# A change to a kernel

A Trainium2 kernel in raw Bass. Each change is traced through the code before it is run; then its result is given, and at the end why.

## The inputs

From the reference program:

~~~python
D_MODEL = 1024
BATCH = 1
SEQ = 512
DEPTH = 1
N_META = 16
BLOCK = 128
META_PAD = BLOCK - N_META
RET_HEADS = 4
RET_DK = D_MODEL // 8
RET_DV = D_MODEL // 4
DIFF_HEADS = 8
DIFF_HD = D_MODEL // 16
DIFF_VD = 2 * DIFF_HD
CONV_WIDTH = D_MODEL
CONV_K = 3
N_BRANCH = 3
BRANCH_W = D_MODEL
D_FF = 4 * D_MODEL
EPS = 1e-6
NEG_INF = -1e30
IN_WIDTHS = (RET_HEADS * RET_DK, RET_HEADS * RET_DK, RET_HEADS * RET_DV, RET_HEADS * RET_DV,
             2 * DIFF_HEADS * DIFF_HD, 2 * DIFF_HEADS * DIFF_HD, DIFF_HEADS * DIFF_VD,
             CONV_WIDTH, CONV_WIDTH, CONV_WIDTH, N_BRANCH * D_MODEL)
D_IN = sum(IN_WIDTHS)
CHUNK = 64
Q_BLOCK = 128
SB_HEADS = 8
SB_HEAD_DIM = 64
GLA_HEADS = 4
GLA_HEAD_DK = 128
GLA_HEAD_DV = 256
GATE_RANK = 16
GATE_TAU = 16.0
D_FF_2 = 2816
CONV_W = 3
N_BRANCHES = 2
SB_WIDTH = SB_HEADS * SB_HEAD_DIM
GLA_K_WIDTH = GLA_HEADS * GLA_HEAD_DK
GLA_V_WIDTH = GLA_HEADS * GLA_HEAD_DV
_drawn_inputs = setup_inputs
def setup_inputs(seed=0):
    out = dict(first_inputs(seed))
    for name, value in second_inputs(seed + 1).items():
        if name != "x":
            out[name + "_2"] = value
    return out
def setup_inputs(seed=0):
    import zlib
    import numpy as np
    out = dict(_drawn_inputs(seed))
    spreads = {}
    factors = {'diff_subln_w': 4.377,
     'gla_head_norm_2': 5.211,
     'norm_mix_post_2': 3.504,
     'norm_ffn_pre_2': 3.202,
     'conv_b_2': 5.115,
     'norm_ffn_post_2': 4.911}
    for name, (base, spread) in spreads.items():
        noise = np.random.default_rng([zlib.crc32(name.encode()), seed]).standard_normal(out[name].shape)
        drawn = base * np.exp(spread * noise) if base else spread * noise
        out[name] = __import__('jax').numpy.asarray(drawn.astype(out[name].dtype))
    for name, factor in factors.items():
        out[name] = (out[name] * factor).astype(out[name].dtype)
    return out
~~~

## The kernel

This version passes the check below. Parts that the changes do not touch are left out, as marked.

~~~python
from contextlib import ExitStack, contextmanager
from functools import partial
import numpy as np
import concourse.bass as bass
from concourse import mybir
F32 = mybir.dt.float32
F32R = mybir.dt.float32r
BF16 = mybir.dt.bfloat16
ALU = mybir.AluOpType
ACT = mybir.ActivationFunctionType
AX = mybir.AxisListType.X
P = 128
D = 1024
KC = D // P
NM = 16
SEQ = 512
T = NM + SEQ
HALF = T // 2
EPS = 1e-6
RH, RDV = 4, 256
# ... lines 21 to 28 left out
SIGMOID, LN_EXP, GELU, SILU = 2, 6, 11, 18
# ... lines 30 to 45 left out
START = {}
for _name, _n in PHASES:
    START[_name] = sum(p[1] for p in PHASES[:len(START)])
NSTRIP = sum(p[1] for p in PHASES)
def pos(base, k=0, i=0, step=2):
    return base + k + step * i, (base + k) // 2 + (step // 2) * i, (base + k) % 2
def flat(ap):
    return ap.rearrange("p a t -> p (a t)")
class Link:
    def __init__(self, eng, sem):
        self.eng, self.sem, self.base, self.n = eng, sem, 0, 0
# ... lines 57 to 61 left out
    def loop(self, first, count, per):
        before = self.base + self.n
# ... lines 64 to 67 left out
        self.base, self.n = before + (count - first) * per, 0
def first_then_loop(eng, count, body):
    body(0)
    with eng.Fori(1, count) as i:
        body(i)
# ... lines 73 to 79 stand in the diff
            return ctx.enter_context(nc.sbuf_tensor(name, shape, dt))
        def sem(name):
            return ctx.enter_context(nc.semaphore(name))
        def shared(name, shape):
            with nc.sbuf_tensor(name, shape, F32) as plain:
                pass
            return plain, sb(name + "_r", shape, F32R)
        xh, xl = sb("xh", [P, KC, T], F32R), sb("xl", [P, KC, T], F32R)
        bh, bl = sb("bh", [P, KC, T], F32R), sb("bl", [P, KC, T], F32R)
        wraw = sb("wraw", [P, 2, KC, P])
        wh, wl = sb("wh", [P, 2, KC, P], F32R), sb("wl", [P, 2, KC, P], F32R)
        qq, qqr = shared("qq", [P, KC, T])
# ... lines 92 to 98 stand in the diff
        rsq = sb("rsq", [P, T])
        wfw = sb("wfw", [P, KC])
        cst = sb("cst", [P, 4, P])
# ... lines 102 to 111 left out
        ps = ctx.enter_context(nc.psum_tensor("ps", [P, 8, 512], F32))
        BW, TH = 4 * P, SEQ // 2
        areas, gate_areas = ([flat(r)[:, 0:7 * BW].rearrange("p (b n) -> p b n", b=7) for r in two_of]
                             for two_of in ((qq, kk), (vt, res)))
        A11, A12, A21, A22, S4, S1, S2 = range(7)
        S3 = A21
# ... lines 118 to 129 stand in the diff
        SBW = SBA + SBB + SBC
        kkf = flat(kk)
        sbt = [kkf[:, SBW * e:SBW * e + SBW] for e in range(2)]
        sbr = [flat(kkr)[:, SBW * e:SBW * e + SBW] for e in range(2)]
# ... lines 134 to 170 left out
        hi_done, lo_done = sem("hi_done"), sem("lo_done")
        mm_done = sem("mm_done")
        evicted = [sem("evicted0"), sem("evicted1")]
        in_ready, op_ready = sem("in_ready"), sem("op_ready")
# ... lines 175 to 182 left out
        sig_done, rsilu_done = sem("sig_done"), sem("rsilu_done")
        meta_scaled, meta_hi = sem("meta_scaled"), sem("meta_hi")
        r1_ready, s2_ready, r2_ready = sem("r1_ready"), sem("s2_ready"), sem("r2_ready")
        ln_done, root_ready = sem("ln_done"), sem("root_ready")
        hf_ready, hf_hi = sem("hf_ready"), sem("hf_hi")
        st_sums, st_hi, st_lo, st_mm, st_copied = (sem(n) for n in ("st_sums", "st_hi", "st_lo", "st_mm", "st_copied"))
# ... lines 189 to 194 stand in the diff
        rz_ready, rs_masked, ro_ready, ro_copied = (sem(n) for n in ("rz_ready", "rs_masked", "ro_ready", "ro_copied"))
        centred, rsq_added, rsum_done, r_scaled = (sem(n) for n in ("centred", "rsq_added", "rsum_done", "r_scaled"))
# ... lines 197 to 201 left out
        mrg_ready, mrg_sum = sem("mrg_ready"), sem("mrg_sum")
# ... lines 203 to 228 left out
        def slot_ap(slot, n):
            return ps[:, 2 * slot, :] if n == SEQ else ps[:, 2 * slot:2 * slot + 2, 0:HALF]
        def row(ap, n):
            return ap[:, NM:T] if n == SEQ else two(ap)
# ... lines 233 to 284 left out
        def by_token(r, t):
            return flat(r)[:, D * t:D * t + D]
        def by_bank(r, t, h):
            return flat(r)[:, D * t + SEQ * h:D * t + SEQ * h + SEQ]
        post_row, scr_rows = vt[:, 4, :], flat(res)
# ... lines 290 to 306 stand in the diff
        def st_bank(which):
            return ps[:, {"x": 4, "e": 5, "b": 6, "a": 7}[which], 0:TH]
        N_ROOTS = 1 + RH + DH + 1
# ... lines 310 to 312 left out
        def _(sp):
            def load(n, slot):
                sp.dma_start(wraw[:, slot], weights[bass.ds(n, 1)].rearrange("a p k n -> p (a k) n"))\
                    .then_inc(w_loaded[slot], 16)
            def strip_pairs(first, end):
                if first < end:
                    with sp.Fori(first, end) as i:
                        for k in range(2):
                            sp.wait_ge(lo_done, 2 * i + k - 1)
                            load(2 * i + k, k)
            for q in range(4):
                sp.dma_start(res[:, 2 * q:2 * q + 2], x_t[:, 2 * q:2 * q + 2]).then_inc(x_in[q], 16)
# ... lines 325 to 327 left out
            def load_area(q, n0):
                for k in range(2):
                    sp.dma_start(st_area(q)[:, 2 * k:2 * k + 2, :].rearrange("p b n -> p (b n)"),
                                 weights[n0 + k].rearrange("p k n -> p (k n)")).then_inc(st_in[q % 2][k], 16)
            gates = gate_pairs()
            strip_pairs(1, 9)
# ... lines 334 to 346 stand in the diff
                    strip_pairs(done, n0 // 2 - ahead)
                    sp.wait_ge(lo_done, n0 - 2 * ahead - (1 if ahead else 2))
                    load_area(q, n0)
                    strip_pairs(n0 // 2 - ahead, n0 // 2)
                    done = n0 // 2 + 1
            strip_pairs(done, n_strips // 2)
            if n_strips % 2:
                sp.wait_ge(lo_done, n_strips - 2)
                load(n_strips - 1, 0)
            for t in range(4):
                for h in range(2):
                    if t == 3 and h == 1:
                        continue
                    sp.wait_ge(out_ready[h], t + 1)
                    sp.dma_start(out[:, t, SEQ * h:SEQ * h + SEQ], by_bank(qq, t, h)).then_inc(stored, 16)
            sp.wait_ge(stored, 128)
        @block.scalar
        def _(act):
            link = Link(act, act_self)
            n_hi = n_sq = n_root = n_added = 0
            n_elsewhere = 0
            def table_set(number):
                act.add_instruction(mybir.InstLoadActFuncSet(name=nc.get_next_instruction_name(),
                                                             engine=mybir.EngineType.Activation,
                                                             act_func_set_id=number))
            def split_hi(n, half, slot):
                act.wait_ge(w_loaded[slot], 16 * half + (16 - 16 * n_elsewhere))
                if not (isinstance(n, int) and n < 2):
                    act.wait_ge(mm_done, n - 1)
                nc.scalar.activation(wh[:, slot], wraw[:, slot], ACT.Copy).then_inc(hi_done, 1)
            def begin(n_half_slot, next_one):
                split_hi(*next_one)
                act.wait_ge(mm_done, n_half_slot[0] + 1)
            def hi_of(dst, src, scale=1.0):
                nc.scalar.activation(dst, src, ACT.Copy, scale=scale).then_inc(hf_hi, 1)
            def root(dst, src, scale, power=-0.5):
                nonlocal n_root
                n_root += 1
                nc.scalar.activation(dst, src, ACT.Ln, bias=small[:, 0:1], scale=scale).then_inc(ln_done, 1)
                act.wait_ge(ln_done, n_root)
                nc.scalar.activation(dst, dst, ACT.Exp, scale=power).then_inc(root_ready, 1)
# ... lines 388 to 403 left out
            for c in range(KC):
                nc.scalar.activation(qq[:, c, :], res[:, c, :], ACT.Square).then_inc(row_squared, 1)
# ... lines 406 to 411 left out
            def t_high(parts, k, n):
                act.wait_ge(t_made, n)
                nc.scalar.activation(parts[0][:, k, :], t_raw_row, ACT.Copy).then_inc(t_hi, 1)
            def st_split_hi(q, n0, b):
                if b < 2:
                    act.wait_ge(st_in[q % 2][b], 16 * (q // 2) + 16)
                if b:
                    act.wait_ge(st_sums, 3 * q + b)
                if b == 3:
                    act.wait_ge(st_mm, 5 * q + 1)
                elif q < GATE_PAIRS:
                    if b or q:
                        act.wait_ge(mm_done, n0 - 2 + b)
                elif st_place(q):
                    act.wait_ge(*((st_mm, 5 * q - 2), (st_mm, 5 * q), (mm_done, n0))[b])
                elif b:
                    act.wait_ge(mm_done, n0 - 2 + b)
                src = st_blocks(q, b)
                nc.scalar.activation(st_w[0][st_slot(q, b)][:, 0:src.shape[-1]], src, ACT.Copy)\
                    .then_inc(hi_done if b % 2 else st_hi, 1)
# ... lines 432 to 439 stand in the diff
            def conv_strips(i):
                for j in range(2):
# ... lines 442 to 460 left out
                    hi_of(flat(bh[:, bass.ds(2 * i + j, 1), NM:T]), hf[:, j, NM:T])
            for i in range(KC // 2):
# ... lines 463 to 480 stand in the diff
                        split_hi(*pos(B, j + 1, i))
            def splits_and_root(B, src, n, dst, early=False):
                nonlocal n_sq, n_added
# ... lines 484 to 486 left out
                for c in range(KC):
                    number, half, slot = pos(B, c)
                    if c >= 3:
                        act.wait_ge(sq_added, n_added + c - 2)
                    if c == KC - 1:
                        act.wait_ge(mm_done, number + 1)
                        nc.scalar.activation(row(tmp[:, c % 2], n), slot_ap(slot, n), ACT.Square).then_inc(sq_ready, 1)
                        continue
                    act.wait_ge(evicted[slot], half + 1)
# ... lines 496 to 505 left out
            def parts_of_rows(B, parts):
                split_hi(*pos(B, 1))
                split_hi(*pos(B, 2))
                for c in range(KC):
                    _, half, slot = pos(B, c)
                    act.wait_ge(evicted[slot], half + 1)
                    parts(c)
                    if c + 2 < KC:
# ... lines 514 to 523 stand in the diff
                    st_copy(q, "a", "b", 3, 1)
                    n_elsewhere += 1
                    for k in range(2):
                        n, half, slot = pos(n0, 2 + k)
# ... lines 528 to 544 stand in the diff
                    split_hi(n, n // 2, n % 2)
                h, step = divmod(i - 4, 4)
                if step == 1 and 0 <= h < RH:
# ... lines 548 to 555 left out
                if step >= 2 and 0 <= h < RH:
                    v = step - 2
                    act.wait_ge(ro_ready, 2 * h + v + 1)
                    if h and v == 0:
# ... lines 560 to 565 stand in the diff
                    if w >= 2:
                        act.wait_ge(r_scaled, 2 * (w - 1))
                    root(xrows[:, 2 + w % 2, NM:T], ps[:, 7, :], 1.0 / RDV)
                    if w == RH - 1:
                        table_set(SILU)
                for c in ret_silu.get(i, ()):
                    n = RSTRIP + 4 * RH + c
                    act.wait_ge(evicted[n % 2], n // 2 + 1)
                    nc.scalar.activation(qq[:, c, NM:T], qq[:, c, NM:T], ACT.Silu).then_inc(rsilu_done, 1)
                for c in ret_parts.get(i, ()):
# ... lines 576 to 582 stand in the diff
                    split_hi(n, n // 2, n % 2)
                if 2 <= i < N_DIFF + 2:
# ... lines 585 to 614 left out
                if step == 1 and 0 <= h < DH:
# ... lines 616 to 618 left out
                    nc.scalar.activation(vt[0:NM, 4, P * h:P * h + P], ps[0:NM, 5, 2 * P:3 * P], ACT.Copy).then_inc(vt_done, 1)
                h, step = divmod(i - 5, 3)
                if step == 0 and 0 <= h < DH:
                    act.wait_ge(do_ready, h + 1)
                    if h >= 2:
                        act.wait_ge(op_ready, 2 * KC + h - 1)
                    nc.scalar.activation(dout[h % 2], ps[:, 6, :], ACT.Copy)
                    nc.scalar.activation(dsq[h % 2], ps[:, 6, :], ACT.Square).then_inc(do_squared, 1)
                    if h == DH - 1:
                        act.dma_start(res[:], x_t).then_inc(res_in, 16)
# ... lines 629 to 640 left out
            for c in range(KC + 1):
                if c < KC:
                    nc.scalar.activation(kk[:, c, NM:T], kk[:, c, NM:T], ACT.Sigmoid).then_inc(dg_ready, 1)
# ... lines 644 to 658 left out
            def st_down(g):
                pairs = st_pairs(g)
# ... lines 661 to 669 left out
            for g in range(4):
                B = START[f"ffn{g}up"]
                woven = g < ST_GROUPS
                def up_strips(i):
                    for j in range(2):
                        p0, p1 = pos(B, j, i), pos(B, j + 1, i)
# ... lines 676 to 683 left out
                        row_ = xh[:, i + 4 * j, NM:T] if woven else flat(xh[:, bass.ds(2 * i + j, 1), NM:T])
# ... lines 685 to 943 left out
            for t in (1, 0):
                if t == 1:
                    act.wait_ge(banks_opened, 1)
                else:
                    _, half, slot = pos(START["glu2down"], 1)
# ... lines 949 to 969 left out
        def _(dve):
# ... lines 971 to 973 left out
            def split_lo(n, half, slot):
                dve.wait_ge(hi_done, n + 1)
                nc.vector.tensor_tensor(wl[:, slot], wraw[:, slot], wh[:, slot].bitcast(F32), ALU.subtract)\
                    .then_inc(lo_done, 1)
            def begin(this, next_one):
                split_lo(*next_one)
                dve.wait_ge(mm_done, this[0] + 1)
# ... lines 981 to 998 left out
            def scaled_by_root(dst, src, n):
                return nc.vector.tensor_tensor(dst, src, row(rsq, n), ALU.mult)
# ... lines 1001 to 1038 left out
            def st_split_lo(q, n0, b):
                dve.wait_ge(*((st_hi, 2 * q + 1), (hi_done, n0 + 1), (st_hi, 2 * q + 2), (hi_done, n0 + 2))[b])
                src, slot = st_blocks(q, b), st_slot(q, b)
                n = src.shape[-1]
                nc.vector.tensor_tensor(st_w[1][slot][:, 0:n], src, st_w[0][slot][:, 0:n].bitcast(F32), ALU.subtract)\
                    .then_inc(lo_done if b % 2 else st_lo, 1)
# ... lines 1045 to 1047 left out
            def conv_strips(i):
                for j in range(2):
                    p = [pos(B, 3 * j + k, i, 6) for k in range(4)]
                    first = i == 0 and j == 0
# ... lines 1052 to 1073 left out
                    else:
                        for b in range(2):
                            st_split_lo(*gate_pairs()[0], b)
                        dve.wait_ge(mm_done, p[2][0] + 1)
                    nc.vector.tensor_tensor(y, ps[:, 6, :] if first else slot_ap(p[2][2], SEQ), y, ALU.mult).then_inc(evicted[p[2][2]], 1)
# ... lines 1079 to 1082 left out
                    if 0 <= k < 4:
                        dve.wait_ge(tx_ready, 2 * k + 2)
                        if k:
                            dve.wait_ge(t_lo, k)
# ... lines 1087 to 1097 left out
            n_sig = 0
            def summed_strips(B, n, take):
# ... lines 1100 to 1107 left out
                for c in range(KC):
# ... lines 1109 to 1112 left out
                    dve.wait_ge(mm_done, p[0] + 1)
                    if c == KC - 1:
                        dve.wait_ge(sq_ready, n_sq + KC)
                    take(c, slot_ap(p[2], n)).then_inc(evicted[p[2]], 1)
# ... lines 1117 to 1120 left out
            def finished_rows(B, src, w, dst, rows, done):
                tok = slice(NM, T)
                for c in range(KC + 1):
# ... lines 1124 to 1128 left out
                    if c:
                        d = c - 1
                        low_part(dst[1][:, d, tok], src[:, d, tok], w(d), dst[0][:, d, tok], n_hi + c)
# ... lines 1132 to 1162 stand in the diff
                    nc.vector.tensor_tensor(e_row, st_bank("e"), r2, ALU.mult).then_inc(evicted[0], 1)
                    st_split_lo(q, n0, 3)
                    dve.wait_ge(st_mm, 5 * q + 4)
                    nc.vector.tensor_tensor(gate2[:, 0, 0:TH], st_bank("x"), r1, ALU.mult).then_inc(evicted[1], 1)
                    split_lo(*pos(n0, 2))
                    dve.wait_ge(st_mm, 5 * q + 5)
                    nc.vector.tensor_tensor(gate2[:, 1, TH:SEQ], st_bank("a"), r2, ALU.mult).then_inc(st_third, 1)
                    dve.wait_ge(evicted[0], n0 // 2 + 1)
                    dve.wait_ge(st_third, q + 1)
                    nc.vector.tensor_tensor(gate2[:, 1, TH:SEQ], gate2[:, 1, TH:SEQ], e_row, ALU.add)
                    split_lo(*pos(n0, 3))
                    dve.wait_ge(mm_done, n0 + 2)
                    link(nc.vector.tensor_tensor(gate2[:, 0, TH:SEQ], st_bank("b"), r2, ALU.mult))
# ... lines 1176 to 1196 stand in the diff
                dve.wait_ge(mm_done, n + 1)
                if h >= RH:
                    ins = scaled_by_root(qq[:, j - 4 * RH, NM:T], ret_ap(j), SEQ)
# ... lines 1200 to 1209 left out
            def masked_scores(h):
# ... lines 1211 to 1213 left out
                for t in range(5):
# ... lines 1215 to 1218 left out
                    dst = at[:, t, q0:SEQ] if t < 4 else atm[0:NM, 0:NM]
                    m_ = tbl[h % 2][:, NM:T] if t == 0 else tbl[h % 2][:, 0:L] if t < 4 else tbl[h % 2][0:NM, 0:NM]
                    nc.vector.tensor_tensor(dst, scores_ap(t), m_, ALU.mult).then_inc(rs_masked, 1)
# ... lines 1222 to 1231 left out
            for i in range(N_RET + 3):
# ... lines 1233 to 1252 left out
                for c in ret_gated.get(i, ()):
                    dve.wait_ge(rsilu_done, c + 1)
                    dve.wait_ge(r_scaled, c + 1)
                    nc.vector.tensor_tensor(qq[:, c, NM:T], qq[:, c, NM:T], kk[:, c, NM:T], ALU.mult).then_inc(hf_ready, 1)
                for c in ret_parts.get(i, ()):
# ... lines 1258 to 1264 stand in the diff
                dve.wait_ge(mm_done, n + 1)
                if h >= DH:
                    ins = scaled_by_root(kk[:, j - N_DIFF, NM:T], diff_ap(j), SEQ)
# ... lines 1268 to 1276 left out
            for i in range(-3, N_DIFF + 6):
# ... lines 1278 to 1312 left out
                if 0 < i <= N_DIFF:
# ... lines 1314 to 1322 left out
                    for e, (b, off) in enumerate(blocks):
                        p2 = prob[w % 2][1][:, off:off + NM + P * (b + 1)]
# ... lines 1325 to 1345 left out
            def gated_sum(B, gates, done, n, dst):
                tok = slice(T - n, T)
                for c in range(KC + 1):
                    if c < KC:
                        p0 = pos(B, c)
# ... lines 1351 to 1366 left out
            def st_down(g):
                B, pairs = START[f"ffn{g}down"], st_pairs(g)
# ... lines 1369 to 1404 left out
            for g in range(4):
                B = START[f"ffn{g}up"]
                woven = g < ST_GROUPS
                def up_strips(i):
                    for j in range(2):
                        p0 = pos(B, j, i)
# ... lines 1411 to 1464 left out
            def sb_evict(j):
# ... lines 1466 to 1468 left out
                dst = two(sb_target(j))
# ... lines 1470 to 1541 left out
            for m in range(4):
                p0 = pos(START["sb_proj"], m)
# ... lines 1544 to 1554 left out
            p0 = pos(START["gla_lr"])
# ... lines 1556 to 1802 left out
        def _(pe):
            n_sq = n_added = 0
            def strip(p, src, n, chunks=range(KC), ready=None, alone=False, between={},
                      bank=None, free=False):
                number, half, slot = p
                hi, lo = (xh, xl) if src == "x" else (bh, bl)
                pe.wait_ge(lo_done if ready is not None else hi_done, number + 1)
                if not free and not (isinstance(half, int) and half == 0) and not (isinstance(number, int) and number == 2):
                    pe.wait_ge(evicted[slot], half)
                if bank is None:
                    bank = 2 * slot if not alone else number % 2 if n == SEQ else 0
                rows = [(slice(NM, T), ps[:, bank, :])] if n == SEQ else \
                    [(slice(HALF * k, HALF * k + HALF), ps[:, bank + k, 0:HALF]) for k in range(2)]
                passes = ((wh, hi), (wh, lo), (wl, hi))
                steps = [(c, *p) for c in chunks for p in passes] if ready is not None else \
                    [(c, *p) for p in passes for c in chunks]
                for k, (c, w, a) in enumerate(steps):
                    if ready is None and w is wl and c == chunks[0]:
                        pe.wait_ge(lo_done, number + 1)
                    elif ready is not None and w is wh and a is hi:
                        pe.wait_ge(ready[0], ready[1] + chunks.index(c) + 1)
                    for tok, o in rows:
                        last = nc.tensor.matmul(o, w[:, slot, c, :], a[:, c, tok], start=(k == 0),
                                                stop=(k == len(steps) - 1))
                    if (k + 1) % 3 == 0 and k // 3 in between:
                        between[k // 3]()
                last.then_inc(mm_done, 1)
# ... lines 1830 to 1881 left out
            def first_strip():
                for c in range(KC):
                    if c == 0:
                        pe.wait_ge(first_lo, 1)
                    elif c == 2:
                        pe.wait_ge(lo_done, 1)
# ... lines 1888 to 1893 left out
                last.then_inc(mm_done, 1)
# ... lines 1895 to 1918 left out
            for k in range(1, 6):
                strip(pos(B, k), "x", SEQ if k % 3 == 2 else T, between={7: first_sums} if k == 1 else {},
                      bank=6 if k == 2 else None)
# ... lines 1922 to 1933 stand in the diff
                for w, a in ((w_hi, acts[0]), (w_hi, acts[1]), (w_lo, acts[0])):
                    if w is w_lo and block == 0:
                        pe.wait_ge(*((st_lo, 2 * q + 1), (lo_done, n0 + 1), (st_lo, 2 * q + 2), (lo_done, n0 + 2))[b])
# ... lines 1937 to 1943 left out
            def st_pair(q, n0, parts, n_t):
                def t_sum(t):
                    return tuple((lambda c, r=r: r[:, c, TH * t:TH * t + TH]) for r in parts)
                pe.wait_ge(st_hi, 2 * q + 1)
                if q > GATE_PAIRS and st_place(q):
                    pe.wait_ge(evicted[1], n0 // 2)
                elif 0 < q < GATE_PAIRS:
                    pe.wait_ge(evicted[1], n0 // 2 - 1)
                st_product(q, n0, "x", 0, 0, quarter(0, FIRST), first=True).then_inc(st_mm, 1)
                pe.wait_ge(hi_done, n0 + 1)
                pe.wait_ge(t_lo, n_t)
                st_product(q, n0, "e", 1, 0, t_sum(T1), first=True).then_inc(st_mm, 1)
                pe.wait_ge(st_copied, 2 * q + 1)
                st_product(q, n0, "a", 1, 1, t_sum(T2)).then_inc(st_mm, 1)
                pe.wait_ge(st_hi, 2 * q + 2)
                st_product(q, n0, "x", 2, 0, quarter(4, FIRST)).then_inc(st_mm, 1)
                pe.wait_ge(st_copied, 2 * q + 2)
                st_product(q, n0, "a", 2, 1, t_sum(T3)).then_inc(st_mm, 1)
                pe.wait_ge(hi_done, n0 + 2)
                pe.wait_ge(lo_done, n0 + 2)
                st_product(q, n0, "b", 3, 1, quarter(4, SECOND)).then_inc(mm_done, 1)
                pe.wait_ge(st_third, q + 1)
                st_product(q, n0, "a", 3, 0, t_sum(T4)).then_inc(mm_done, 1)
            def open_banks(rows=bh):
                for z in (6, 7):
                    last = nc.tensor.matmul(ps[:, z, :], rows[:, 0, NM:NM + P], rows[:, 0, NM:T], start=True, stop=True)
                last.then_inc(st_open, 1)
# ... lines 1971 to 1988 left out
            def turn_ret_values(h):
# ... lines 1990 to 1992 left out
                for v in range(2):
                    for kb in range(4):
                        nc.tensor.transpose(ps[:, 2 + v, P * kb:P * kb + P], tmp[:, v, P * kb:P * kb + P], ident)
                    nc.tensor.transpose(ps[0:NM, 4, P * v:P * v + P], tmp[:, v, SEQ:T], ident).then_inc(vtr_done, 1)
# ... lines 1997 to 2006 left out
            def ret_sums(h):
                pe.wait_ge(rsq_added, h + 1)
                if h:
                    pe.wait_ge(root_ready, 1 + h)
                nc.tensor.matmul(ps[:, 7, :], ones, xrows[:, 0, NM:T], start=True, stop=True).then_inc(rsum_done, 1)
            for i in range(N_RET):
# ... lines 2013 to 2019 left out
                if step >= 2 and 0 <= h < RH:
                    products(h, step - 2)
                n = RSTRIP + i
# ... lines 2023 to 2029 stand in the diff
                    for n in (DSTRIP + 3 * h, DSTRIP + 3 * h + 1):
                        pe.wait_ge(evicted[n % 2], n // 2 + 1)
# ... lines 2032 to 2054 left out
            def diff_products(h):
                pe.wait_ge(dt_copied, 3 * h + 3)
                if h:
                    pe.wait_ge(root_ready, 1 + RH + h)
# ... lines 2059 to 2244 left out
            p0 = pos(START["gla_lr"])
# ... lines 2246 to 2358 left out
            def chunk_products(g, c, n_g, tiles, w, a, halves_of=(0, 1)):
                slot = (START[f"glu{g}down"] + c) % 2
                for t in tiles:
                    for h in halves_of:
                        first = c == 0 and w is wh and a is bh and g < 2
# ... lines 2364 to 2367 left out
            def token_major_product(g, n_g, done):
                B = START[f"glu{g}down"]
                passes = ((wh, bh), (wh, bl), (wl, bh))
                if g == 2:
                    _, half, slot = pos(B, 0)
                    pe.wait_ge(evicted[slot], half)
# ... lines 2374 to 2377 left out
                for c in range(n_g - n_last):
                    pe.wait_ge(hi_done, B + c + 1)
                    pe.wait_ge(op_ready, done + c + 1)
                    for pair in ((2, 3), (0, 1)):
# ... lines 2382 to 2385 left out
                        elif c == 0 and pair == (0, 1):
                            for _, half, slot in (pos(B, 0), pos(B, 1)):
                                pe.wait_ge(evicted[slot], half)
                            if g == 2:
                                pe.wait_ge(tile_seeded, 4)
                        for w, a in passes:
                            if w is wl and pair == (2, 3):
                                pe.wait_ge(lo_done, B + c + 1)
                            last = chunk_products(g, c, n_g, pair, w, a)
                    last.then_inc(mm_done, 1)
                c = n_g - 1
                if n_last == 2:
                    pe.wait_ge(lo_done, B + c)
                    pe.wait_ge(op_ready, done + c)
# ... lines 2400 to 2402 left out
                pe.wait_ge(lo_done, B + n_g)
                pe.wait_ge(op_ready, done + n_g)
                for t in range(4):
# ... lines 2406 to 2411 left out
                    else:
                        for w, a in passes:
                            last = chunk_products(g, c, n_g, (t,), w, a)
                        last.then_inc(tile_done if t < 3 else mm_done, 1)
            done = 8 * KC + SBP
# ... lines 2417 to 2422 stand in the diff
                    strip(pos(B, 3), "x", SEQ, bank=2 * pos(B, 3)[2] + 1, free=True, between={2: glu_sums})
                    for k in range(4):
# ... lines 2425 to 2437 left out
        def _(pool):
            def weight_sums(q):
                r = st_area(q)
                for k in range(2):
                    pool.wait_ge(st_in[q % 2][k], 16 * (q // 2) + 16)
                nc.gpsimd.tensor_tensor(r[:, S1, :], r[:, A21, :], r[:, A22, :], ALU.add).then_inc(st_first, 1)
                pool.wait_ge(st_first, q + 1)
                nc.gpsimd.tensor_tensor(r[:, S2, :], r[:, S1, :], r[:, A11, :], ALU.subtract).then_inc(st_sums, 1)
                nc.gpsimd.tensor_tensor(r[:, S3, :], r[:, A11, :], r[:, A21, :], ALU.subtract).then_inc(st_sums, 1)
                pool.wait_ge(st_sums, 3 * q + 1)
                nc.gpsimd.tensor_tensor(r[:, S4, :], r[:, A12, :], r[:, S2, :], ALU.subtract).then_inc(st_sums, 1)
            for q, _ in gate_pairs():
                weight_sums(q)
            for h in range(RH + DH):
# ... lines 2452 to 2457 stand in the diff
                elif h > RH + 1:
                    pool.wait_ge(ds_ready, 3 * (h - RH - 1))
# ... lines 2460 to 2488 left out
            for t in range(3):
# ... lines 2490 to 2492 left out
                nc.gpsimd.tensor_tensor(q, q, by_bank(kk, t, 1), ALU.add).then_inc(out_ready[1], 1)
# ... lines 2494 to 2497 left out
def weight_strips(a):
    w = a["w_in"][0]
    rq, rk, rv, rg, dq, dk, dv, cb, cc, cx, gates = (0, 512, 1024, 2048, 3072, 4096, 5120, 6144, 7168, 8192, 9216)
    s = []
    def tiles(w, first, n):
        return strips_of(w, range(first, first + P * n, P))
    def woven(*lists):
        return [x for group in zip(*lists) for x in group]
    s += woven(tiles(w, cc, 8), tiles(w, cx, 8), tiles(w, cb, 8))
    gated, branch = tiles(w, gates + 2 * D, 8), tiles(a["w_branch"][0, 2], 0, 8)
    for k in range(0, 8, 2):
        s += gated[k:k + 2] + branch[k:k + 2]
# ... lines 2510 to 2516 stand in the diff
    for g in range(4):
        up = tiles(a["w_up"][0], g * D, 8)
        s += [up[c] for c in FF1_ORDER[g]] + tiles(a["w_down"][0][g * D:g * D + D], 0, 8)
    s += second_strips(a, tiles, woven)
# ... lines 2521 to 2525 left out
def second_strips(a, tiles, woven):
# ... lines 2527 to 2538 left out
    first = 0
# ... lines 2540 to 2562 left out
    for name, (_, n) in COLS.items():
# ... lines 2564 to 2584 left out
def kernel(**inputs):
    import concourse.bacc as bacc
    from concourse.bass_utils import run_bass_kernel_spmd
    arrays = device_inputs({k: np.asarray(v) for k, v in inputs.items()})
    nc = bacc.Bacc("TRN2", target_bir_lowering=False, num_devices=1)
    args = {n: nc.dram_tensor(f"{n}_dram", v.shape, F32, kind="ExternalInput").ap() for n, v in arrays.items()}
# ... lines 2591 to 2597 stand in the diff
~~~

## The check

Each version is built for the chip and then run in the instruction-level simulator with its race detector on. The run must end, and the outputs must be finite and agree with the reference within bounds. A version can fail by a data race, a semaphore race, a deadlock, NaN or inf, wrong values, a read of memory that it has not written, or a refusal by the build. The simulator fills memory that was never written with NaN and refuses most reads of bytes that still belong to an earlier tile.

## Change 1, to the kernel above

~~~diff
--- before.py
+++ after.py
@@ -73,7 +73,7 @@
 def two(ap):
     return ap.rearrange("p (h t) -> p h t", h=2)
 def build(nc, weights, cols, tables, consts, lam_rows, post_rows, x_t, meta2_t, wgk, gla_masks, res_dram,
-          mrg_dram, out):
+          mrg_dram, tx_dram, out):
     ctx = ExitStack()
     with ctx:
         def sb(name, shape, dt=F32):
@@ -92,7 +92,7 @@
         kk, kkr = shared("kk", [P, KC, T])
         vt, vtr = shared("vt", [P, 5, D])
         mrg, mrgr = shared("mrg", [P, KC, T])
-        res = sb("res", [P, KC, T])
+        res, resr = shared("res", [P, KC, T])
         tmp = sb("tmp", [P, 2, T])
         hf, hfr = shared("hf", [P, 2, T])
         gate, gater = shared("gate", [P, T])
@@ -118,12 +118,12 @@
         st_w = ([wh[:, k].rearrange("p k n -> p (k n)") for k in range(2)] + [flat(vtr)[:, 4 * D:5 * D]],
                 [wl[:, k].rearrange("p k n -> p (k n)") for k in range(2)] + [flat(xrowsr)[:, 0:D]])
         t_raw_row = flat(xrows)[:, D:2 * D]
-        t_parts, tx_parts = ([flat(r)[:, 0:4 * D].rearrange("p (c n) -> p c n", c=4) for r in two_of]
-                             for two_of in ((mrgr, vtr), (qqr, kkr)))
+        t_parts, tx_parts, tr_parts = ([flat(r)[:, 0:4 * D].rearrange("p (c n) -> p c n", c=4) for r in two_of]
+                                       for two_of in ((mrgr, vtr), (qqr, kkr), (vtr, resr)))
         tx_rows = flat(mrg)[:, 0:2 * SEQ].rearrange("p (r n) -> p r n", r=2)
         T1, T3, T2, T4 = range(4)
         FIRST, SECOND = slice(NM, NM + TH), slice(NM + TH, T)
-        gate2 = tmp[:, :, NM:T]
+        gate2, gate2_ret = tmp[:, :, NM:T], t_raw_row.rearrange("p (r n) -> p r n", r=2)
         scr = res[:, :, :].rearrange("p c t -> p (c t)")
         SBP = SH // 2
         SBA, SBB, SBC = SEQ, 400, 448
@@ -189,6 +189,7 @@
         st_third, st_last, st_open = sem("st_third"), sem("st_last"), sem("st_open")
         t_made, t_hi, t_lo = sem("t_made"), sem("t_hi"), sem("t_lo")
         st_first, tx_ready, gates_made = sem("st_first"), sem("tx_ready"), sem("gates_made")
+        tx_saved, tx_back = sem("tx_saved"), sem("tx_back")
         st_in = [[sem(f"st_in{e}{k}") for k in range(2)] for e in range(2)]
         vtr_done, vt_done = sem("vtr_done"), sem("vt_done")
         lam_sums, lam_exps, eps_set = sem("lam_sums"), sem("lam_exps"), sem("eps_set")
@@ -290,17 +291,19 @@
         def banks(t):
             return ps[:, 2 * t:2 * t + 2, :].rearrange("p b n -> p (b n)")
         n_strips = NSTRIP
-        GATE_PAIRS, ST_GROUPS, ST_PAIRS = 4, 3, 3
+        CONV_PAIRS, GATE_PAIRS, ST_GROUPS, ST_PAIRS = 4, 7, 3, 3
         def st_pairs(g):
             return [(GATE_PAIRS + ST_PAIRS * g + m - 1, START[f"ffn{g}down"] + 2 * m, 2 * m) for m in range(1, 4)]
-        def gate_pairs():
-            return [(m, START["conv_out"] + 4 * m) for m in range(GATE_PAIRS)]
+        def gate_pairs(stage="conv"):
+            if stage == "conv":
+                return [(m, START["conv_out"] + 4 * m) for m in range(CONV_PAIRS)]
+            return [(CONV_PAIRS + m, START["ret_out"] + 4 + 4 * m) for m in range(GATE_PAIRS - CONV_PAIRS)]
         def st_place(q):
-            return q if q < GATE_PAIRS else (q - GATE_PAIRS) % ST_PAIRS
+            return q % CONV_PAIRS if q < GATE_PAIRS else (q - GATE_PAIRS) % ST_PAIRS
         def st_slot(q, b):
             return (b + 2) % 3 if q < GATE_PAIRS else (4 * st_place(q) + b + 2) % 3
         def st_area(q):
-            return (gate_areas if q < GATE_PAIRS else areas)[q % 2]
+            return (gate_areas if q < CONV_PAIRS else areas)[q % 2]
         def st_blocks(q, b):
             first, n = ((A11, 1), (S1, 2), (A12, 2), (A22, 2))[b]
             return st_area(q)[:, first:first + n, :].rearrange("p b n -> p (b n)")
@@ -334,13 +337,26 @@
             load_area(*gates[0])
             strip_pairs(9, 12)
             for m, (q, n0) in enumerate(gates):
-                if m + 1 < GATE_PAIRS:
+                if m + 1 < CONV_PAIRS:
                     sp.wait_ge(*((lo_done, n0 - 2) if m else (t_made, 4)))
                     load_area(*gates[m + 1])
                 for k in range(2):
                     sp.wait_ge(lo_done, n0 - 1 + k)
                     load(n0 + 2 + k, k)
-            done = START["ret_qkv"] // 2
+            gates = gate_pairs("ret")
+            strip_pairs(START["ret_qkv"] // 2, gates[0][1] // 2)
+            sp.wait_ge(op_ready, 2 * KC)
+            for m, (q, n0) in enumerate(gates):
+                if m == 0:
+                    load_area(*gates[0])
+                    load_area(*gates[1])
+                for k in range(2):
+                    sp.wait_ge(lo_done, n0 - 1 + k)
+                    load(n0 + 2 + k, k)
+                if m == 0:
+                    sp.wait_ge(lo_done, n0 + 2)
+                    load_area(*gates[2])
+            done = START["diff_qkv"] // 2
             for g in range(ST_GROUPS):
                 for q, n0, _ in st_pairs(g):
                     ahead = 3 if st_place(q) == 0 else 0
@@ -432,8 +448,8 @@
             def st_copy(q, src, dst, product, k):
                 act.wait_ge(st_mm, 5 * q + product)
                 if k == 0:
-                    if q in (0, GATE_PAIRS):
-                        act.wait_ge(st_open, 2 if q else 1)
+                    if q in (0, CONV_PAIRS, GATE_PAIRS):
+                        act.wait_ge(st_open, {0: 1, CONV_PAIRS: 2, GATE_PAIRS: 3}[q])
                     if q:
                         act.wait_ge(st_last, q)
                 nc.scalar.activation(st_bank(dst), st_bank(src), ACT.Copy).then_inc(st_copied, 1)
@@ -463,18 +479,6 @@
                 conv_strips(i)
             n_hi += KC
             n_sig = 0
-            def gates_out(B, n, ahead=False):
-                nonlocal n_sig
-                table_set(SIGMOID)
-                def gate_and_branch(i):
-                    p0, p1, p2 = pos(B, 0, i), pos(B, 1, i), pos(B, 2, i)
-                    if not (ahead and isinstance(i, int)):
-                        split_hi(*p1)
-                    split_hi(*p2)
-                    act.wait_ge(evicted[p0[2]], p0[1] + 1)
-                    nc.scalar.activation(gate[:, T - n:T], gate[:, T - n:T], ACT.Sigmoid).then_inc(sig_done, 1)
-                first_then_loop(act, KC, gate_and_branch)
-                table_set(LN_EXP)
             def splits(B, count):
                 with act.Fori(0, count // 2) as i:
                     for j in range(2):
@@ -514,10 +518,8 @@
                         split_hi(*pos(B, c + 3))
             def splits_one(B):
                 split_hi(*pos(B, 1))
-            def paired_gates():
-                nonlocal n_sig, n_elsewhere
-                table_set(SIGMOID)
-                pairs = gate_pairs()
+            def paired_gates(pairs, rows):
+                nonlocal n_elsewhere
                 for m, (q, n0) in enumerate(pairs):
                     st_copy(q, "x", "a", 1, 0)
                     st_split_hi(q, n0, 3)
@@ -528,17 +530,22 @@
                         act.wait_ge(st_mm, 5 * q + (3, 5)[k])
                         act.wait_ge(w_loaded[slot], 16 * half + (16 - 16 * n_elsewhere))
                         nc.scalar.activation(wh[:, slot], wraw[:, slot], ACT.Copy).then_inc(hi_done, 1)
-                    if m + 1 < GATE_PAIRS:
+                    if m + 1 < len(pairs):
                         st_split_hi(*pairs[m + 1], 0)
-                    act.wait_ge(gates_made, m + 1)
-                    nc.scalar.activation(gate2, gate2, ACT.Sigmoid).then_inc(sig_done, 2)
-                    if m + 1 < GATE_PAIRS:
+                    act.wait_ge(gates_made, q + 1)
+                    nc.scalar.activation(rows, rows, ACT.Sigmoid).then_inc(sig_done, 2)
+                    if m + 1 < len(pairs):
                         for b in (1, 2):
                             st_split_hi(*pairs[m + 1], b)
                     else:
                         split_hi(*pos(n0, 4))
                 table_set(LN_EXP)
-            paired_gates()
+            table_set(SIGMOID)
+            act.wait_ge(t_lo, 4)
+            for k, r in enumerate((qqr, kkr)):
+                act.dma_start(tx_dram[k], flat(r)[:, 0:4 * D].bitcast(F32)).then_inc(tx_saved, 16)
+            paired_gates(gate_pairs(), gate2)
+            act.wait_ge(tx_saved, 32)
             for i in range(N_RET + 3):
                 if i <= N_RET:
                     n = RSTRIP + i + 1
@@ -560,6 +567,9 @@
                         act.wait_ge(rsum_done, h)
                     nc.scalar.activation(kk[:, 2 * h + v, NM:T], ps[:, 5 + v, :], ACT.Copy)
                     nc.scalar.activation(xrows[:, v, NM:T], ps[:, 5 + v, :], ACT.Square).then_inc(ro_copied, 1)
+                    if 2 * h + v == 2 * RH - 1:
+                        for k, r in enumerate((vtr, resr)):
+                            act.dma_start(flat(r)[:, 0:4 * D].bitcast(F32), tx_dram[k]).then_inc(tx_back, 16)
                 if step == 1 and 0 <= h - 1 < RH:
                     w = h - 1
                     act.wait_ge(rsum_done, w + 1)
@@ -576,7 +586,22 @@
                     act.wait_ge(hf_ready, c + 1)
                     hi_of(bh[:, c, NM:T], qq[:, c, NM:T])
             n_hi += KC
-            gates_out(START["ret_out"], SEQ, ahead=True)
+            def retention_gates():
+                B, pairs = START["ret_out"], gate_pairs("ret")
+                table_set(SIGMOID)
+                for i in range(2):
+                    p0, p1, p2 = pos(B, 0, i), pos(B, 1, i), pos(B, 2, i)
+                    if i:
+                        split_hi(*p1)
+                        st_split_hi(*pairs[0], 0)
+                    else:
+                        split_hi(*p2)
+                    act.wait_ge(evicted[p0[2]], p0[1] + 1)
+                    nc.scalar.activation(gate[:, NM:T], gate[:, NM:T], ACT.Sigmoid).then_inc(sig_done, 1)
+                for b in (1, 2):
+                    st_split_hi(*pairs[0], b)
+                paired_gates(pairs, gate2_ret)
+            retention_gates()
             for i in range(-3, N_DIFF + 6):
                 if i < N_DIFF + 5:
                     n = DSTRIP + i + 4
@@ -1132,31 +1157,8 @@
                         if d:
                             dve.wait_ge(row_squared, done + c)
                             add_squares(d, tok, *rows)
-            def branch_out(B, n, first, ahead=False):
-                nonlocal n_sig
-                def gate_and_branch(i):
-                    p0, p1, p2 = pos(B, 0, i), pos(B, 1, i), pos(B, 2, i)
-                    if not (ahead and isinstance(i, int)):
-                        split_lo(*p1)
-                    dve.wait_ge(mm_done, p0[0] + 1)
-                    dve.wait_ge(evicted[p1[2]], p1[1])
-                    scaled_by_root(row(gate[:, :], n), slot_ap(p0[2], n), n).then_inc(evicted[p0[2]], 1)
-                    begin(p1, p2)
-                    dve.wait_ge(sig_done, i + (n_sig + 1))
-                    m = flat(mrg[:, bass.ds(i, 1), T - n:T])
-                    m = m if n == SEQ else two(m)
-                    dst = m if first else row(tmp[:, 0], n)
-                    nc.vector.tensor_tensor(dst, slot_ap(p1[2], n), row(gate[:, :], n), ALU.mult)\
-                        .then_inc(evicted[p1[2]], 1)
-                    if not first:
-                        dve.wait_ge(evicted[p1[2]], p1[1] + 1)
-                        nc.vector.tensor_tensor(m, m, row(tmp[:, 0], n), ALU.add).then_inc(mrg_sum, 1)
-                first_then_loop(dve, KC, gate_and_branch)
-                n_sig += KC
-            def paired_gates():
-                nonlocal n_sig
+            def paired_gates(pairs, gate2, done, first):
                 r1, r2 = rsq[:, FIRST], rsq[:, SECOND]
-                pairs = gate_pairs()
                 e_row = gate[:, NM:NM + TH]
                 for m, (q, n0) in enumerate(pairs):
                     dve.wait_ge(st_mm, 5 * q + 2)
@@ -1176,21 +1178,26 @@
                     nc.vector.tensor_tensor(gate2[:, 1, 0:TH], st_bank("a"), r1, ALU.mult).then_inc(st_last, 1)
                     nc.vector.tensor_tensor(gate2[:, 0, TH:SEQ], gate2[:, 0, TH:SEQ], e_row, ALU.add)\
                         .then_inc(gates_made, 1)
-                    if m + 1 < GATE_PAIRS:
+                    if m + 1 < len(pairs):
                         st_split_lo(*pairs[m + 1], 0)
                     for k in range(2):
                         n, half, slot = pos(n0, 2 + k)
+                        row_ = mrg[:, done + 2 * m + k, NM:T]
                         if k == 0:
-                            dve.wait_ge(sig_done, n_sig + 2 * m + 2)
+                            dve.wait_ge(sig_done, n_sig + done + 2 * m + 2)
                         dve.wait_ge(mm_done, n + 1)
-                        nc.vector.tensor_tensor(mrg[:, 2 * m + k, NM:T], slot_ap(slot, SEQ), gate2[:, k, :], ALU.mult)\
-                            .then_inc(evicted[slot], 1)
-                        if m + 1 < GATE_PAIRS:
+                        nc.vector.tensor_tensor(row_ if first else tmp[:, k, NM:T], slot_ap(slot, SEQ), gate2[:, k, :],
+                                                ALU.mult).then_inc(evicted[slot], 1)
+                        if not first:
+                            dve.wait_ge(evicted[slot], half + 1)
+                            nc.vector.tensor_tensor(row_, row_, tmp[:, k, NM:T], ALU.add).then_inc(mrg_sum, 1)
+                        if m + 1 < len(pairs):
                             st_split_lo(*pairs[m + 1], k + 1)
                         elif k == 0:
                             split_lo(*pos(n0, 4))
-                n_sig += KC
-            paired_gates()
+            paired_gates(gate_pairs(), gate2, 0, True)
+            n_sig += KC
+            dve.wait_ge(tx_saved, 32)
             def ret_evict(j):
                 n = RSTRIP + j
                 h, kind = divmod(j, 4)
@@ -1258,7 +1265,30 @@
                     dve.wait_ge(hf_ready, c + 1)
                     lo_of(bl[:, c, NM:T], qq[:, c, NM:T], bh[:, c, NM:T], op_ready, n_hi + c + 1)
             n_hi += KC
-            branch_out(START["ret_out"], SEQ, False, ahead=True)
+            def retention_gates():
+                B, pairs = START["ret_out"], gate_pairs("ret")
+                for i in range(2):
+                    p0, p1, p2 = pos(B, 0, i), pos(B, 1, i), pos(B, 2, i)
+                    if i:
+                        split_lo(*p1)
+                    dve.wait_ge(mm_done, p0[0] + 1)
+                    dve.wait_ge(evicted[p1[2]], p1[1])
+                    scaled_by_root(gate[:, NM:T], slot_ap(p0[2], SEQ), SEQ).then_inc(evicted[p0[2]], 1)
+                    if i:
+                        for b in range(2):
+                            st_split_lo(*pairs[0], b)
+                    else:
+                        split_lo(*p2)
+                    dve.wait_ge(mm_done, p1[0] + 1)
+                    dve.wait_ge(sig_done, n_sig + i + 1)
+                    nc.vector.tensor_tensor(tmp[:, i, NM:T], slot_ap(p1[2], SEQ), gate[:, NM:T], ALU.mult)\
+                        .then_inc(evicted[p1[2]], 1)
+                    dve.wait_ge(evicted[p1[2]], p1[1] + 1)
+                    nc.vector.tensor_tensor(mrg[:, i, NM:T], mrg[:, i, NM:T], tmp[:, i, NM:T], ALU.add).then_inc(mrg_sum, 1)
+                st_split_lo(*pairs[0], 2)
+                paired_gates(pairs, gate2_ret, 2, False)
+            retention_gates()
+            n_sig += KC
             def diff_evict(j):
                 n = DSTRIP + j
                 h, kind = divmod(j, 3)
@@ -1922,12 +1952,6 @@
             with pe.Fori(1, KC // 2) as i:
                 for k in range(6):
                     strip(pos(B, k, i, 6), "x", SEQ if k % 3 == 2 else T)
-            def branch_strips(B, n, readyb):
-                strip(pos(B, 0), "x", n)
-                strip(pos(B, 1), "b", n, ready=(op_ready, readyb))
-                with pe.Fori(1, KC) as i:
-                    strip(pos(B, 0, i), "x", n)
-                    strip(pos(B, 1, i), "b", n)
             def st_product(q, n0, bank, b, block, acts, first=False):
                 k = st_slot(q, b)
                 w_hi, w_lo = (st_w[p][k][:, BW * block:BW * block + BW].rearrange("p (c n) -> p c n", c=4) for p in range(2))
@@ -2023,7 +2047,16 @@
                 k = n - 1 if i >= 4 and T in (ret_width(i), ret_width(i - 1)) else n - 2
                 pe.wait_ge(evicted[k % 2], k // 2 + 1)
                 strip((n, n // 2, n % 2), "x", ret_width(i), bank=ret_bank(i), free=True)
-            branch_strips(START["ret_out"], SEQ, KC)
+            B = START["ret_out"]
+            for k in range(4):
+                strip(pos(B, k), "b" if k % 2 else "x", SEQ, ready=(op_ready, KC) if k == 1 else None)
+            pe.wait_ge(root_ready, 1 + RH)
+            open_banks(xh)
+            pe.wait_ge(tx_back, 32)
+            for q, n0 in gate_pairs("ret"):
+                st_pair(q, n0, tr_parts, 4)
+                for k in range(2):
+                    strip(pos(n0, 2 + k), "b", SEQ)
             def diff_logits(i):
                 h, s = divmod(i, 3)
                 if s == 0:
@@ -2417,6 +2450,8 @@
             for g, n_g in enumerate(FFN2_GROUPS):
                 B = START[f"glu{g}up"]
                 if g == 0:
+                    for k in range(14):
+                        nc.tensor.matmul(ps[:, 7, :], bh[:, 0, 0:P], bh[:, 1, NM:T], start=True, stop=True)
                     two_strips(B, 5 * KC)
                     pe.wait_ge(rows_copied, KC)
                     strip(pos(B, 2), "x", T, bank=6, free=True)
@@ -2452,6 +2487,8 @@
                 if h == 0:
                     pool.wait_ge(op_ready, KC)
                 elif h == RH:
+                    for q, _ in gate_pairs("ret"):
+                        weight_sums(q)
                     pool.wait_ge(op_ready, 2 * KC)
                 elif 1 < h < RH:
                     pool.wait_ge(rs_masked, 5 * (h - 1))
@@ -2510,7 +2547,10 @@
     for h in range(RH):
         s += tiles(w, rq + P * h, 1) + tiles(w, rk + P * h, 1) + tiles(w, rv + RDV * h, 2)
     s += tiles(w, rg, 8)
-    s += woven(tiles(w, gates, 8), tiles(a["w_branch"][0, 0], 0, 8))
+    gated, branch = tiles(w, gates, 8), tiles(a["w_branch"][0, 0], 0, 8)
+    s += woven(gated[0:2], branch[0:2])
+    for k in range(2, 8, 2):
+        s += gated[k:k + 2] + branch[k:k + 2]
     s += woven(tiles(w, dq, 8), tiles(w, dk, 8), tiles(w, dv, 8))
     s += tiles(w, gates + D, 8) + tiles(a["w_branch"][0, 1], 0, 8)
     s += tiles(a["w_out"][0], 0, 8)
@@ -2591,7 +2631,8 @@
     res_dram = nc.dram_tensor("res_dram", [P, KC, T], F32).ap()
     mrg_dram = nc.dram_tensor("mrg_dram", [P, KC, T], F32).ap()
     out = nc.dram_tensor("out_dram", [P, SEQ // P, D], F32, kind="ExternalOutput").ap()
-    build(nc, res_dram=res_dram, mrg_dram=mrg_dram, out=out, **args)
+    tx_dram = nc.dram_tensor("tx_dram", [2, P, 4 * D], F32).ap()
+    build(nc, res_dram=res_dram, mrg_dram=mrg_dram, tx_dram=tx_dram, out=out, **args)
     r = run_bass_kernel_spmd(nc, [{f"{n}_dram": v for n, v in arrays.items()}], core_ids=[0])
     got = r.results[0]["out_dram"]
     return np.ascontiguousarray(got.transpose(1, 0, 2).reshape(1, SEQ, D))
~~~

### Trace

1. Hunks in order.
- `build`, `kernel`: new DRAM tensor `tx_dram` [2, P, 4*D].
- `res` becomes the pair `res, resr`. New views are `tr_parts` = (vtr, resr)[0:4096] and `gate2_ret` = xrows[1024:2048]. New semaphores are `tx_saved`, `tx_back`.
- `CONV_PAIRS`=4, `GATE_PAIRS`=7, and `gate_pairs("ret")` = q 4,5,6 at n0 = B+4, B+8, B+12, with B = START["ret_out"].
- SP: loads for those pairs into qq, kk, qq.
- ACT: `st_open` thresholds, `gates_out` removed, tx saved and restored by DMA, `retention_gates`.
- DVE: `branch_out` removed, `paired_gates` generalised, `retention_gates`.
- PE: `branch_strips` removed, four plain strips, `open_banks(xh)`, three `st_pair`s, and 14 matmuls into bank 7 before glu0.
- Pool: `weight_sums` for the ret pairs. `weight_strips`: gate/branch order.

2. Weight order. `woven(gated[0:2], branch[0:2])` gives gate0, branch0, gate1, branch1 at B..B+3. Each later group is two gates at n0, n0+1 and two branches at n0+2, n0+3. PE strips B..B+3 alternate "x" and "b", and `st_pair` followed by two "b" strips matches the rest. Sixteen strips remain, so the next phase keeps its START.

3. Is tx saved before qq and kk are overwritten? ACT waits `t_lo, 4`, then issues two DMAs that each add 16 to `tx_saved`. ACT and DVE both wait 32 before the retention loop. The full 32 means both have landed. The conv pairs only read tx_parts meanwhile. The `t_lo` producers stand in DVE's conv code before its `paired_gates`; part of that code is left out, but the printed order shows no cycle.

4. The restore. ACT issues it after the last `ro_ready` wait (8), so the last retention products have finished reading vt. The DRAM bytes were complete, because ACT waited `tx_saved` itself. PE waits `tx_back, 32` before the first pair. The Trainium skill says a DMA that casts must come from GpSimd; both sides are viewed as float32, so ACT may issue it. Columns 0:4096 of vt leave vt[:, 4, :], which is weight slot 2, untouched. Retention's other uses of res are in omitted lines.

5. Can SP overwrite qq or kk too early? `sp.wait_ge(op_ready, 2 * KC)` means 16: eight conv low parts and eight retention ones. Each retention low part follows its high part and its product with kk, so both tensors have been consumed. That wait follows loads up to B+3, the last of which needs `lo_done` = B+2. DVE makes strip B+1's low part in the retention loop, so SP reaches the wait.

6. `st_in` by hand: q0 and q2 bring parity 0 to 32, q4 needs 48, q6 needs 64. On parity 1, q1 and q3 give 32, q5 needs 48, and q7 in the ffn needs 64. Numbering is continuous. The q6 load reuses qq after `lo_done` = n0+2 of q4, which comes from block 3's split, the last read of that area.

7. wraw slots. For q4, load n0+2 waits `lo_done` n0-1, when strip B+2 (same slot) is split; load n0+3 waits n0, covering B+3. At q6 the last loads are B+14, B+15, and `done = START["diff_qkv"] // 2` continues at B+16. `n_elsewhere` rises from 4 to 7, one per pair, matching the strips that skipped w_loaded.

8. First trips of `retention_gates`.
- i=0: ACT splits B+2 after mm_done B+1 and waits for the gate. DVE scales B's product, splits B+2's low part, then waits sig_done 9.
- i=1: ACT splits B+3, then block 0 of q4 into slot 2 (mm_done B+2). DVE splits B+3, scales the gate, and takes blocks 0 and 1.
- Does DVE's block 1 wait on ACT, which waits on DVE? ACT needs evicted[0] for B+2, and that increment precedes block 1 on DVE. The cycle does not form. lo_done then reads n0+1, as PE expects.
- Blocks 1 and 2 overwrite wh slots 0 and 1 after mm_done B+3 and B+4, which cover strips B+2 and B+3, the strips that read them.

9. Pool reaches the ret sums at h == RH before any diff work. q4 makes st_sums 13, 14, 15 as `3 * q + b` asks. q6 waits for SP's third load, which depends only on q4's splits; Pool is not needed between. No deadlock.

10. Counters in the pairs. gates_made is q+1. sig_done is 8+2+2m+2: 12, 14, 16, against ACT's 8+1+1+2+2+2 = 16. mrg_sum gets 2+6 = 8. st_last and st_third stay one per pair; st_hi for q4 needs 9, after eight. PE's `evicted[1], n0 // 2 - 1` for q5 and q6 is exactly the previous pair's read of bank 4.

11. Accumulation in banks 6 and 7. Retention used both. PE waits `root_ready, 1 + RH` = 5; the last root reads bank 7 and follows ACT's copies of banks 5 and 6. `open_banks(xh)` then sets all the bits. ACT's first copy waits st_open 2 at q4 and 3 at q7, matching the added opening. Neither value can be met by an earlier opening.

12. Scratch overlap. Slot 2's low part is xrows[0:1024]; `gate2_ret` is xrows[1024:2048]. The squares and roots formerly there were used before DVE's r_scaled work ended. `tmp[:, k]` is written, waited on through `evicted[slot], half + 1`, then added by DVE. The old `branch_out` had the same read-after-write wait, so none is lost.

13. End of the stage. The last ACT `split_hi(*pos(n0, 4))` is B+16, and DVE does its low part between the two branch evictions. SP loads it after lo_done B+15, i.e. strip B+14 split. The diff loop starts at DSTRIP+1 as before. LN_EXP is set again at the end of ACT's `paired_gates`.

14. The 14 matmuls write bank 7 with no wait of their own. Is bank 7 still being read, or bh being written? Ordinary strips use banks 0 to 3, and glu0 itself puts strip B+2 in banks 6 and 7. That strip has further waits ahead of it (`two_strips`, rows_copied), so this access is earlier than before. glu reads "x", and glu hidden parts go to bh only later. The result is unused, and later strips start with start=True. Whether bh[:, 0, 0:16] was written and where bank 7 was last read stand in omitted lines; no printed line shows a conflict.

15. Names. Printed calls of `gates_out`, `branch_out` and `branch_strips` are all removed; no assignment to n_sig remains inside a function that dropped nonlocal. `tx_dram` is passed by keyword.

16. Weighing: slots, counts and hand-overs all close. The riskiest new access is the restore into vtr and resr, closed by `ro_ready` 8 before it and `tx_back` 32 after it. The unguarded bank 7 matmuls keep some residual doubt. The forecast is a pass.

Verdict before the run: it passes the check (chance of passing: 73 in 100).

### Result

The version passed the check. It also gave the right result on a Trainium2 chip.

## Why change 1 passed

A near version read memory that it had not written, or went out of bounds:

~~~text
RuntimeError: Attempt to read data for sbuf tensor qq (id: 13) accessed memory that's potentially conflicting with
  - qq_r (line 80, 
~~~

From that version to this one:

~~~diff
--- before.py
+++ after.py
@@ -543,6 +543,6 @@
             table_set(SIGMOID)
             act.wait_ge(t_lo, 4)
-            for k, r in enumerate((qq, kk)):
-                act.dma_start(tx_dram[k], flat(r)[:, 0:4 * D]).then_inc(tx_saved, 16)
+            for k, r in enumerate((qqr, kkr)):
+                act.dma_start(tx_dram[k], flat(r)[:, 0:4 * D].bitcast(F32)).then_inc(tx_saved, 16)
             paired_gates(gate_pairs(), gate2)
             act.wait_ge(tx_saved, 32)
@@ -569,6 +569,6 @@
                     nc.scalar.activation(xrows[:, v, NM:T], ps[:, 5 + v, :], ACT.Square).then_inc(ro_copied, 1)
                     if 2 * h + v == 2 * RH - 1:
-                        for k, r in enumerate((vt, res)):
-                            act.dma_start(flat(r)[:, 0:4 * D], tx_dram[k]).then_inc(tx_back, 16)
+                        for k, r in enumerate((vtr, resr)):
+                            act.dma_start(flat(r)[:, 0:4 * D].bitcast(F32), tx_dram[k]).then_inc(tx_back, 16)
                 if step == 1 and 0 <= h - 1 < RH:
                     w = h - 1
~~~

The easiest place to break is the save of the tx parts. `shared` gives `qq` and `qqr` the same bytes: it opens the plain tensor, closes it, then allocates the `_r` twin. `tx_parts` is built on `(qqr, kkr)`, so the parts belong to `qq_r` and `kk_r` when they are saved. The version reads them under that name, `flat(r)[:, 0:4 * D].bitcast(F32)` over `(qqr, kkr)`.

The near version read `flat(r)[:, 0:4 * D]` over `(qq, kk)`. Its message names exactly that pair: a read of `qq` conflicting with `qq_r`. The deciding rule comes from the message and the stated check: most reads, this DMA's read of its source among them, must use the tensor that owns the bytes.

The restore follows the same pattern. It writes `(vtr, resr)`, the tensors `tr_parts` hands to the matmuls; the near version wrote `(vt, res)`. The run stopped at `qq`, so failure there is likely but not run.

With the `_r` names, `bitcast(F32)` keeps the restore free of a cast; the Trainium skill allows a casting DMA only from GpSimd and counts any float32r destination as a cast. In the save, it keeps the source float32, like `tx_dram`. Order is held by `act.wait_ge(t_lo, 4)` before the save, `tx_saved` 32 before retention, and `pe.wait_ge(tx_back, 32)` before the first retention pair. The chip run gave the right result.

The trace in hindsight. The forecast was right. Steps 3 and 4 decided it: the waits on `tx_saved` and `tx_back`, and the float32 views. They are incomplete: step 4 took `bitcast` only as the answer to the cast rule, and no step asked which of `qq` and `qq_r` owned the saved bytes, which is what the near version broke. Recounted and holding: `st_in` 48 and 64, `sig_done` 12, 14, 16, `st_sums` 13 to 15, `root_ready` 5, `n_elsewhere` 7. Step 14 on the 14 matmuls into bank 7, step 12 on the earlier xrows users and step 4 on retention's other uses of `res` rested on left-out lines; the pass settles them for the simulator, and the chip gave the right result in the run reported.

To carry over. When a change adds a DMA that saves or restores a buffer having a plain and a float32r twin on the same bytes, check that it names the twin that wrote the bytes or that the later readers use, and that a bitcast keeps both sides float32 if ACT issues it.
